# A change to a kernel

A Trainium2 kernel in Tile for eight cores. Each change is traced through the code before it is run; then its result is given, and at the end why.

## The inputs

From the reference program:

~~~python
D_MODEL = 1024
BATCH = 1
SEQ = 512
DEPTH = 1
N_Q_HEADS = 16
N_KV_HEADS = 2
HEAD_DIM = 64
Q_PER_KV = N_Q_HEADS // N_KV_HEADS
WINDOW = 128
BLOCK = 128
ROPE_THETA = 500000.0
ROPE_DIM = HEAD_DIM // 4
ATTN_W = N_Q_HEADS * HEAD_DIM
KV_W = N_KV_HEADS * HEAD_DIM
CONV_CH = D_MODEL
CONV_WIDTH = 31
D_FF = 2816
PLE_DIM = 256
EPS = 1e-6
NEG_INF = -1e30
SPLIT_SIZES = (ATTN_W, KV_W, KV_W, 2 * CONV_CH, 2 * D_MODEL)
D_IN = sum(SPLIT_SIZES)
kernel_name = "hybrid_swa_sink_conformer_conv_macaron_ple"
_drawn_inputs = setup_float32
def setup_float32(seed: int = 0) -> dict:
    key = jax.random.key(0)
    ks = jax.random.split(key, 32)
    def nrm(k, shape, scale):
        return jax.random.normal(k, shape, jnp.float32) * scale
    def gain(k, shape):
        return 1.0 + 0.05 * jax.random.normal(k, shape, jnp.float32)
    L = DEPTH
    return {
        "x": nrm(ks[0], (BATCH, SEQ, D_MODEL), 1.0),
        "p": nrm(ks[1], (DEPTH, BATCH, SEQ, PLE_DIM), 1.0),
        "ffn1_norm": gain(ks[2], (L, D_MODEL)),
        "ffn1_wgu": nrm(ks[3], (L, D_MODEL, 2 * D_FF), D_MODEL ** -0.5),
        "ffn1_wdown": nrm(ks[4], (L, D_FF, D_MODEL), D_FF ** -0.5),
        "mix_norm": gain(ks[5], (L, D_MODEL)),
        "w_in": nrm(ks[6], (L, D_MODEL, D_IN), D_MODEL ** -0.5),
        "q_norm": gain(ks[7], (L, HEAD_DIM)),
        "k_norm": gain(ks[8], (L, HEAD_DIM)),
        "sinks": nrm(ks[9], (L, N_Q_HEADS), 0.5),
        "attn_proj": nrm(ks[10], (L, ATTN_W, D_MODEL), ATTN_W ** -0.5),
        "dw_w": nrm(ks[11], (L, CONV_WIDTH, CONV_CH), CONV_WIDTH ** -0.5),
        "dw_b": nrm(ks[12], (L, CONV_CH), 0.02),
        "conv_ln_g": gain(ks[13], (L, CONV_CH)),
        "conv_ln_b": nrm(ks[14], (L, CONV_CH), 0.02),
        "conv_proj": nrm(ks[15], (L, CONV_CH, D_MODEL), CONV_CH ** -0.5),
        "w_out": nrm(ks[16], (L, D_MODEL, D_MODEL), D_MODEL ** -0.5),
        "ffn2_norm": gain(ks[17], (L, D_MODEL)),
        "ffn2_wgu": nrm(ks[18], (L, D_MODEL, 2 * D_FF), D_MODEL ** -0.5),
        "ffn2_wdown": nrm(ks[19], (L, D_FF, D_MODEL), D_FF ** -0.5),
        "ple_proj": nrm(ks[20], (L, PLE_DIM, D_MODEL), PLE_DIM ** -0.5),
        "ple_norm": gain(ks[21], (L, D_MODEL)),
        "ple_gate_norm": gain(ks[22], (L, D_MODEL)),
        "ple_gate_w": nrm(ks[23], (L, D_MODEL, D_MODEL), D_MODEL ** -0.5),
    }
def setup_float32(seed=0):
    import zlib
    import numpy as np
    out = dict(_drawn_inputs(seed))
    spreads = {}
    factors = {'ffn1_norm': 2.785,
     'mix_norm': 2.999,
     'q_norm': 8.0,
     'k_norm': 8.0,
     'sinks': 59.437,
     'dw_b': 4.876,
     'conv_ln_g': 3.26,
     'conv_ln_b': 8.0,
     'ffn2_norm': 3.318,
     'ple_gate_norm': 53.808,
     'ple_norm': 8.0}
    for name, (base, spread) in spreads.items():
        noise = np.random.default_rng([zlib.crc32(name.encode()), seed]).standard_normal(out[name].shape)
        drawn = base * np.exp(spread * noise) if base else spread * noise
        out[name] = __import__('jax').numpy.asarray(drawn.astype(out[name].dtype))
    for name, factor in factors.items():
        out[name] = (out[name] * factor).astype(out[name].dtype)
    return out
def setup_inputs():
    return {k: jnp.asarray(v).astype(jnp.bfloat16) for k, v in setup_float32(0).items()}
~~~

## The kernel

This version passes the check below. Parts that the changes do not touch are left out, as marked.

~~~python
import ml_dtypes
import numpy as np
import concourse.bass as bass
from concourse import mybir
BF = mybir.dt.bfloat16
F32 = mybir.dt.float32
FH = mybir.dt.float16
I32 = mybir.dt.int32
AF = mybir.ActivationFunctionType
OP = mybir.AluOpType
AX = mybir.AxisListType
NCORE = 8
S = 512
D = 1024
KB = 8
FF = 2816
FS = FF // NCORE
MB = [128, 128, 96]
NCH = 2
# ... lines 20 to 25 stand in the diff
        "ffn1_wdown": (None, AW, None),
        "ffn2_wdown": (None, AW, None),
        "dw_w": (None, None, AW),
        "dw_b": (None, AW),
        "sinks": (None, AW),
    }
def _consts():
    q = np.arange(128)[:, None]
    kj = np.arange(256)[None, :]
    delta = q + 128 - kj
    valid = (delta >= 0) & (delta < 128)
    mask = np.where(valid, 0.0, -1e30)
    mask0 = np.where(valid & (kj >= 128), 0.0, -1e30)
# ... lines 39 to 45 left out
def kernel(tc, ins, outs):
    nc = tc.nc
    out = outs[0]
    V, A, P, T = nc.vector, nc.scalar, nc.gpsimd, nc.tensor
    cb_np, cs_np = _consts()
    cb_d = nc.inline_tensor(cb_np, name="cst_b")
    cs_d = nc.inline_tensor(cs_np, name="cst_f")
    with (
        tc.sbuf_pool(name="wts", bufs=1) as W,
        tc.sbuf_pool(name="act", bufs=1) as X,
        tc.sbuf_pool(name="tmp", bufs=1) as Y,
        tc.psum_pool(name="pmm", bufs=4) as PM,
        tc.psum_pool(name="psm", bufs=1) as PS,
        tc.psum_pool(name="ptr", bufs=2) as PT,
    ):
        def rx(name, shape, dt=FH):
            return [X.tile(shape, dt, name=f"{name}{h}") for h in range(NCH)]
        r1 = rx("r1_", [128, NCORE, KB * TS])
        g1 = rx("g1_", [128, NCORE, KB * TS])
# ... lines 65 to 73 stand in the diff
                inc = cc.remote_dma_broadcast_einops(dst[:], src[:], remote_sem=sem, **kw)
                cc.wait_inc(sem, inc, acquire=[dst[:]])
            def a2a(dst, src):
                exch(dst, src, rearrange="R p S f -> S p R f")
            def ag(dst, src):
                exch(dst, src, repeat="R p f -> S p R f")
            cb = W.tile([128, 640], BF, name="cb")
            cs = W.tile([128, 4, 2, 16], F32, name="cs")
            vecs = W.tile([80, 128], BF, name="vecs")
            g3b = W.tile([128, 3, 64], BF, name="g3b")
            snk = W.tile([128, 2], BF, name="snk")
# ... lines 85 to 91 stand in the diff
            wmx = W.tile([128, KB, 768], BF, name="wmx")
            wap = W.tile([128, KB, D], BF, name="wap")
            wcp = W.tile([128, KB, D], BF, name="wcp")
            wou = W.tile([128, KB, D], BF, name="wou")
            wgu2 = wgu1
            wd2 = wd1
            wpp = W.tile([128, 2, D], BF, name="wpp")
            wgt = xw
            warm = W.tile([128, 1], F32, name="warm")
            V.memset(warm[:], 0.0)
            A.activation(warm[:], warm[:], AF.Tanh)
# ... lines 103 to 108 stand in the diff
                sy.dma_start(out=xs[:, t, :], in_=xr[:, t, :])
            pid = sy.partition_id()
            nrow = 0
            vrow = {}
            for nm, n in (("dw_b", 1), ("mix_norm", 8), ("ffn2_norm", 8), ("ple_gate_norm", 8),
                          ("ple_norm", 8), ("conv_ln_g", 8), ("conv_ln_b", 8)):
                P.dma_start(out=vecs[nrow:nrow + n, :], in_=ins[nm][0, :].rearrange("(k p) -> k p", p=128))
                vrow[nm] = nrow
                nrow += n
            vec_rows = nrow
            dww = W.tile([31, 128], BF, name="dww")
            P.dma_start(out=dww[:], in_=ins["dw_w"][0, :, :])
            P.dma_start(out=cb[:, 128:640], in_=cb_d[:, 128:640])
            P.dma_start(out=cs[:].rearrange("p a b c -> p (a b c)"), in_=cs_d[:, :])
            for i, nm in enumerate(("q_norm", "q_norm", "k_norm")):
                P.dma_start(out=g3b[:, i, :], in_=ins[nm][0, :].partition_broadcast(128))
            P.dma_start(out=snk[:], in_=ins["sinks"][0, :].partition_broadcast(128))
            def hold(dma, ins_after):
                if ins_after is not None:
# ... lines 128 to 130 left out
            def load_gu(wt, src, after=None):
                v = src[0].rearrange("(k p) f -> p k f", p=128)
                for half in range(2):
                    for o in range(2):
                        hold(sy.dma_start(
                            out=wt[:, 4 * half:4 * half + 4, o * FS:(o + 1) * FS],
                            in_=v[:, 4 * half:4 * half + 4, bass.ds(pid * FS + o * FF, FS)]), after)
            def load_dn(wt, src, after=None):
                hold(sy.dma_start(out=wt[:, 0:2, :], in_=src[0, 0:256, :].rearrange("(i p) f -> p i f", p=128)), after)
# ... lines 140 to 162 left out
            identh = W.tile([128, 128], FH, name="identh")
# ... lines 164 to 190 left out
            def vec(nm):
                return vt[:, vrow[nm]:vrow[nm] + 8]
            def bc(v, n):
                return v.unsqueeze(2).to_broadcast([128, v.shape[1], n])
# ... lines 195 to 209 left out
            def rsq(ms, n, tag, fill=()):
                fill = iter(fill)
                def slot():
                    for f in fill:
                        f()
                        break
                y = Y.tile([128, n], F32, name="yy", tag="yy" + tag)
                a = Y.tile([128, n], F32, name="aa", tag="aa" + tag)
                t = Y.tile([128, n], F32, name="tt", tag="tt" + tag)
                V.tensor_scalar(y[:].bitcast(I32), ms.bitcast(I32), -0.5, float(0x5F3759DF), OP.mult, OP.add)
                slot()
                V.tensor_tensor(a[:], y[:], y[:], OP.mult)
                slot()
                V.tensor_tensor(t[:], a[:], ms, OP.mult)
                slot()
                V.tensor_scalar(a[:], t[:], 0.37524651, -1.25158828, OP.mult, OP.add)
                slot()
                V.tensor_tensor(a[:], a[:], t[:], OP.mult)
                for f in fill:
                    f()
                V.scalar_tensor_tensor(y[:], a[:], 1.87634259, y[:], OP.add, OP.mult)
                return y
            def addeps(ss, n, scale, tag):
                ms = Y.tile([128, n], F32, name="ms", tag="ms" + tag)
                V.tensor_scalar(ms[:], ss, scale, EPS, OP.mult, OP.add)
                return ms[:]
            def sumsq(sq, n):
                pn = PS.tile([128, n], F32, name="pn", tag="sm")
                T.matmul(pn[:], onef[:], epsf[:, 0:n], start=True, stop=False)
# ... lines 239 to 251 stand in the diff
                ss = Y.tile([128, 2], F32, name="ss", tag="ss")
                for i in range(2):
                    t = 2 * h + i
                    jk = Y.tile([128, D], BF, name="jk", tag="k2", bufs=4)
                    if i == 0:
                        A.activation(jk[:], xs[:, t, :], AF.Square, accum_out=ss[:, i:i + 1])
                    else:
                        V.scalar_tensor_tensor(jk[:], xs[:, t, :], 1.0, xs[:, t, :], OP.mult, OP.mult, accum_out=ss[:, i:i + 1])
                rs = rsq(addeps(ss[:], 2, 1.0 / D, "p"), 2, "p")
                for i in range(2):
                    t = 2 * h + i
                    xn = Y.tile([128, D], FH, name="xn", tag="k2", bufs=4)
                    V.tensor_scalar(xn[:], xs[:, t, :], rs[:, i:i + 1], None, OP.mult)
                    xnd[t] = xn
            def prepT(t):
                pt = PT.tile([128, KB, 128], FH, name="pt", tag="tr")
                for k in range(KB):
                    T.transpose(pt[:, k, :], xnd[t][:, 128 * k:128 * k + 128], identh[:])
                o = xnT[:, :, 128 * t:128 * t + 128]
                V.tensor_tensor(o[:, 0:5], pt[:, 0:5], bc(vt1[:, 0:5], 128), OP.mult)
                for k in range(5, 8):
                    A.activation(o[:, k], pt[:, k], AF.Copy, scale=vt1[:, k:k + 1])
            def prep_own():
                pt = PT.tile([128, KB, NCH * TS], BF, name="pto", tag="tr")
                for k in range(KB):
                    T.transpose(pt[:, k, :], xo[:, 128 * k:128 * k + 128], ident[0:NCH * TS, 0:NCH * TS])
                A.copy(xres[:].rearrange("p h k t -> p k h t"), pt[:].rearrange("p k (h t) -> p k h t", h=NCH))
            ats = {}
# ... lines 280 to 303 stand in the diff
                for f in range(0, KB, 2):
                    pd = PM.tile([128, 2, CT], F32, name="pd", tag="mm")
                    for j in range(2):
                        c = (f + j) * 128
                        for i, m in enumerate(MB):
                            T.matmul(pd[:, j, :], wd[0:m, i, c:c + 128], at[0:m, i, :], start=(i == 0), stop=(i == 2))
                    src = pd[:].rearrange("p j (r t) -> p j r t", t=TS)
                    if f == KB - 2:
                        V.tensor_copy(sv[:, f, :, :], src[:, 0])
                        A.copy(sv[:, f + 1, :, :], src[:, 1])
                    elif f % 4 == 0:
# ... lines 315 to 320 stand in the diff
                t2 = Y.tile([128, 2, KB * TS], FH, name="t2", tag="k1", bufs=5)
                t3 = Y.tile([128, KB * TS], F32, name="t3", tag="k1", bufs=5)
                xv = xres[:, h].rearrange("p k t -> p (k t)")
                return [lambda: V.tensor_tensor(t1[:], rcv[:, 0:4, :], rcv[:, 4:8, :], OP.add),
                        lambda: V.tensor_tensor(t2[:], t1[:, 0:2, :], t1[:, 2:4, :], OP.add),
                        lambda: V.tensor_tensor(t3[:], t2[:, 0, :], t2[:, 1, :], OP.add),
                        lambda: V.scalar_tensor_tensor(xv, t3[:], 0.25, xv, OP.mult, OP.add)]
            def fold(rcv, h):
                return [f() for f in folds(rcv, h)][0]
            def pfold(rcv, h):
                pf = PS.tile([128, KB * TS], F32, name="pf", tag="sm")
                for r in range(NCORE):
# ... lines 333 to 346 stand in the diff
                pq = PM.tile([128, 2, CT], F32, name="pq", tag="mm")
                for t in range(2):
# ... lines 349 to 354 stand in the diff
                ss = Y.tile([128, 6], F32, name="ssq", tag="ssq")
                V.tensor_reduce(ss[:].rearrange("p (a b) -> p a b", a=2), sq[:].rearrange("p a (b d) -> p a b d", d=64), AX.X, OP.add)
                zn = Y.tile([128, 2, 3, 64], F32, name="zn", tag="zn")
                V.tensor_tensor(zn[:].rearrange("p a b d -> p a (b d)"), pq[:, :, 0:192],
# ... lines 359 to 365 stand in the diff
                V.tensor_tensor(zf, zf, rs[:].unsqueeze(2).to_broadcast([128, 6, 64]), OP.mult)
                qk = Y.tile([128, 2, 4, 64], FH, name="qk", tag="k1", bufs=5)
                ra = Y.tile([128, 2, 3, 16], F32, name="ra", tag="ra")
                rb = Y.tile([128, 2, 3, 16], F32, name="rb", tag="rb")
                cst = cs[:, 2 * h:2 * h + 2]
                V.tensor_tensor(ra[:], zn[:, :, :, 0:16], cst[:, :, 0, :].unsqueeze(2).to_broadcast([128, 2, 3, 16]), OP.mult)
                for a_, b_ in ((0, 8), (8, 0)):
                    V.tensor_tensor(rb[:, :, :, a_:a_ + 8], zn[:, :, :, b_:b_ + 8],
                                    cst[:, :, 1, a_:a_ + 8].unsqueeze(2).to_broadcast([128, 2, 3, 8]), OP.mult)
                V.tensor_tensor(qk[:, :, 0:3, 0:16], ra[:], rb[:], OP.add)
                P.tensor_copy(qk[:, :, 0:3, 16:64], zn[:, :, :, 16:64])
                P.tensor_copy(qk[:, :, 3, :], qk[:, :, 2, :])
                st[h]["qk"] = qk
            def mixU(h):
                gv = st[h]["gv"]
                pu = PM.tile([128, 2, CT], F32, name="pu", tag="mm")
# ... lines 382 to 388 stand in the diff
                gv, mv = st[h]["gv"], st[h]["mv"]
                for o in range(2):
# ... lines 391 to 397 stand in the diff
            def mixT(h):
                qk = st[h]["qk"]
                pt = PT.tile([128, 4, 128], FH, name="pqk", tag="tr")
                for t in range(2):
                    T.transpose(pt[:, t, :], qk[:, t, 0:2, :].rearrange("p a d -> p (a d)"), identh[:])
                    T.transpose(pt[:, 2 + t, :], qk[:, t, 2:4, :].rearrange("p a d -> p (a d)"), identh[:])
                qT = Y.tile([128, 2, 128], FH, name="qT", tag="qT")
                V.tensor_copy(qT[:], pt[:, 0:2, :])
                c0 = 128 + CT * h
                for i in range(2):
                    A.copy(kT[i][64 * i:64 * i + 64, c0:c0 + CT].rearrange("p (t q) -> p t q", t=2), pt[64 * i:64 * i + 64, 2:4, :])
                st[h]["qT"] = qT
            def mixS(h):
                qT = st[h]["qT"]
                mx = Y.tile([128, 2, 2], F32, name="mx", tag="mx")
                nm = Y.tile([128, 2, 2], F32, name="nm", tag="nm")
                es = Y.tile([128, 2, 2], F32, name="es", tag="es")
                ls = Y.tile([128, 2, 2], F32, name="ls", tag="ls")
                pr = Y.tile([128, 4, 256], BF, name="pr", tag="k2", bufs=4)
                pss = []
                for hd in range(2):
                    ps = PM.tile([128, 2, 256], F32, name="ps", tag="mm")
                    pss.append(ps)
                    for n in range(2):
                        T.matmul(ps[:, n, :], ident, mask0 if (h == 0 and n == 0) else mask, start=True, stop=False)
                        T.matmul(ps[:, n, :], qT[:, n, :], kT[hd][:, (2 * h + n) * 128:(2 * h + n) * 128 + 256], start=False, stop=True)
                for hd in range(2):
                    V.tensor_reduce(mx[:, hd, :], pss[hd][:], AX.X, OP.max)
                    V.scalar_tensor_tensor(nm[:, hd, :], mx[:, hd, :], -1.0, nsnf[:, hd, :], OP.mult, OP.min)
                    V.tensor_tensor(es[:, hd, :], snf[:, hd, :], nm[:, hd, :], OP.add)
                    for n in range(2):
                        A.activation(pr[:, 2 * hd + n, :], pss[hd][:, n, :], AF.Exp, bias=nm[:, hd, n:n + 1], accum_out=ls[:, hd, n:n + 1])
                A.activation(es[:], es[:], AF.Exp)
                st[h].update(ls=ls, es=es)
                st[h]["pr"] = pr
            def conv(h, j0, j1):
                if j0 == 0:
                    st[h]["pc"] = PS.tile([128, CT], F32, name="pc", tag="pc", bufs=1)
                pc, mv = st[h]["pc"], st[h]["mv"]
                for j in range(j0, j1):
                    T.matmul(pc[:], diag[:, j, :], ub[:, CT * h + j:CT * h + j + CT], start=(j == 0), stop=(j == 30))
# ... lines 439 to 466 stand in the diff
                    for k in range(KB):
                        T.matmul(ps[:, f, :], w[:, k, 128 * f:128 * f + 128], rhs(k), start=(k == 0), stop=(k == KB - 1))
            def postA(h):
                d = st[h]
                m = d["m"] = mr[h][:].rearrange("p r (s t) -> p r s t", t=TS)
                pn = PS.tile([128, TS], F32, name="pmu", tag="sm")
                for k in range(KB):
                    mm = T.matmul(pn[:], rmean[:], m[:, k, 1, :], start=(k == 0), stop=(k == KB - 1))
                mu = Y.tile([128, TS], F32, name="mu", tag="mu")
                V.tensor_copy(mu[:], pn[:])
                yc = Y.tile([128, KB, TS], F32, name="yc", tag="k1", bufs=5)
                V.tensor_tensor(yc[:], m[:, :, 1, :], mu[:].unsqueeze(1).to_broadcast([128, KB, TS]), OP.subtract)
                sq = Y.tile([128, KB, TS], BF, name="sqy", tag="sqy")
                A.activation(sq[:], yc[:], AF.Square)
                yg = Y.tile([128, KB, TS], F32, name="yg", tag="k1", bufs=5)
                P.tensor_tensor(yg[:], yc[:], bc(vec("conv_ln_g"), TS), OP.mult)
                d.update(sq=sq, yg=yg)
                return mm
            def postB(h):
                d = st[h]
                d["pa"] = PM.tile([128, KB, TS], F32, name="pa", tag="mm")
                sqmm(d["pa"], wap, lambda k: d["m"][:, k, 0, :])
                m1 = d["m1"] = Y.tile([128, KB, TS], BF, name="m1", tag="m1")
                return lambda: V.tensor_tensor(m1[:], d["pa"][:], d["m"][:, :, 2, :], OP.mult)
            def postV(h, fill=()):
                d = st[h]
                yg = d["yg"]
                rs = rsq(sumsq(d["sq"], TS), TS, f"r{TS}", fill)
                V.tensor_tensor(yg[:], yg[:], rs[:].unsqueeze(1).to_broadcast([128, KB, TS]), OP.mult)
                V.tensor_tensor(yg[:], yg[:], bc(vec("conv_ln_b"), TS), OP.add)
                th = Y.tile([128, KB, TS], F32, name="thy", tag="k1", bufs=5)
                A.activation(th[:], yg[:], AF.Tanh, scale=0.5)
                sT = d["sT"] = Y.tile([128, KB, TS], BF, name="sT", tag="sT")
                V.scalar_tensor_tensor(sT[:], th[:], 1.0, yg[:], OP.add, OP.mult)
            def postC(h):
                d = st[h]
                pcv = PM.tile([128, KB, TS], F32, name="pcv", tag="mm")
                sqmm(pcv, wcp, lambda k: d["sT"][:, k, :])
                m2 = Y.tile([128, KB, TS], F32, name="m2", tag="k1", bufs=5)
                V.scalar_tensor_tensor(m2[:], pcv[:], 0.5, d["m"][:, :, 3, :], OP.mult, OP.mult)
                mg = d["mg"] = Y.tile([128, KB, TS], BF, name="mg", tag="mg")
                V.tensor_tensor(mg[:], d["m1"][:], m2[:], OP.add)
            def postX(h):
                px = PM.tile([128, KB, TS], F32, name="px", tag="mm")
# ... lines 511 to 635 stand in the diff
~~~

## The check

Each version is built for the chip and then run in the instruction-level simulator with its race detector on. The run must end, and the outputs must be finite and agree with the reference within bounds. A version can fail by a data race, a semaphore race, a deadlock, NaN or inf, wrong values, a read of memory that it has not written, or a refusal by the build. The simulator fills memory that was never written with NaN and refuses most reads of bytes that still belong to an earlier tile. Tile gives a tile its slot at its first write; tiles of one tag take their slots in the order in which the code first writes them, while other ready work may be reordered; a deadlock over slots is found when the kernel is built.

## Change 1, to the kernel above

~~~diff
--- before.py
+++ after.py
@@ -20,6 +20,7 @@
 CT = S // NCH
 TS = CT // NCORE
 EPS = 1e-6
+NWARM = 22
 AW = ("core_a", "core_b", "hbm")
 def input_shard_spec():
     return {
@@ -65,9 +66,10 @@
         mr = rx("mr_", [128, NCORE, 4 * TS], BF)
         g2 = rx("g2_", [128, NCORE, KB * TS])
         r2 = rx("r2_", [128, NCORE, KB * TS])
-        fr = rx("fr_", [128, NCORE, 256], BF)
-        shared = [t[:] for l in (r1, g1, mr, g2, r2, fr) for t in l]
-        with tc.collective(replica_groups=[list(range(NCORE))], shared_outs=shared, sems=6 * NCH) as cc:
+        frt = rx("fr_", [128, NCORE, 256], BF)
+        fr = [frt[i // 2][64 * (i % 2):64 * (i % 2) + 64, :, :] for i in range(2 * NCH)]
+        shared = [t[:] for l in (r1, g1, mr, g2, r2, frt) for t in l]
+        with tc.collective(replica_groups=[list(range(NCORE))], shared_outs=shared, sems=5 * NCH + 4) as cc:
             free_sems = list(cc.sems)
             def exch(dst, src, **kw):
                 sem = free_sems.pop(0)
@@ -85,7 +87,7 @@
             xw = X.tile([128, KB, D], BF, name="xw")
             xs = xw[:, 0:4, :]
             xnT = xw[:, 4:8, :].rearrange("p a (b s) -> p (a b) s", s=S).bitcast(FH)
-            xo = X.tile([NCH * TS, D], BF, name="xo")
+            xo = X.tile([NCH * TS, D], BF, name="xo", tag="xoer")
             pown = X.tile([NCH * TS, 256], BF, name="pown")
             wgu1 = W.tile([128, KB, 2 * FS], BF, name="wgu1")
             wd1 = W.tile([128, 3, D], BF, name="wd1")
@@ -103,6 +105,11 @@
             A.dma_start(out=cb[:, 0:128], in_=cb_d[:, 0:128])
             v1 = W.tile([8, 128], BF, name="v1")
             A.dma_start(out=v1[:], in_=ins["ffn1_norm"][0, :].rearrange("(k p) -> k p", p=128))
+            wz = W.tile([128, 256], BF, name="wz")
+            V.memset(wz[:], 0.0)
+            wp = PT.tile([128, 256], F32, name="wp", tag="tr")
+            for _ in range(NWARM):
+                T.matmul(wp[:], wz[:, 0:128], wz[:], start=True, stop=True)
             sy = nc.sync
             xr = ins["x"][0].rearrange("(t p) f -> p t f", p=128)
             for t in range(2):
@@ -239,13 +246,32 @@
                 for k in range(KB):
                     T.matmul(pn[:], ones[:], sq[:, k, :], start=False, stop=(k == KB - 1))
                 return pn[:]
-            def rms_T(xT, nm, n, outt, fill=()):
-                sq = Y.tile([128, KB, n], BF, name="sq", tag=f"sq{n}")
-                A.activation(sq[:], xT, AF.Square)
-                xg = Y.tile([128, KB, n], F32, name="xg", tag=f"xg{n}" if n != TS else "k1", bufs=1 if n != TS else 5)
-                P.tensor_tensor(xg[:], xT, bc(vec(nm), n), OP.mult)
-                rs = rsq(sumsq(sq, n), n, f"r{n}", fill)
-                V.tensor_tensor(outt, xg[:], rs[:].unsqueeze(1).to_broadcast([128, KB, n]), OP.mult)
+            class Norm:
+                def __init__(self, xT, nm, n):
+                    self.xT, self.nm, self.n = xT, nm, n
+                def sq(self, xg=None, eng=None):
+                    n = self.n
+                    self.q = Y.tile([128, KB, n], BF, name="sq", tag=f"sq{n}", bufs=2 if n == TS else 1)
+                    A.activation(self.q[:], self.xT, AF.Square)
+                    if xg is None:
+                        xg = Y.tile([128, KB, n], F32, name="xg", tag="k2" if n != TS else "k1", bufs=4 if n != TS else 5)
+                    self.xg = xg
+                    (eng or P).tensor_tensor(xg[:], self.xT, bc(vec(self.nm), n), OP.mult)
+                    return self
+                def mm(self):
+                    self.pn = sumsq(self.q, self.n)
+                    return self
+                def rs(self, fill=()):
+                    self.r = rsq(self.pn, self.n, f"r{self.n}", fill)
+                    self.rb = self.r[:].unsqueeze(1).to_broadcast([128, KB, self.n])
+                    return self
+                def out(self, outt):
+                    V.tensor_tensor(outt, self.xg[:], self.rb, OP.mult)
+                def ag(self, dst, fill=()):
+                    self.rs(fill)
+                    hs = Y.tile([128, KB * TS], FH, name="hs", tag="hs")
+                    self.out(hs[:].rearrange("p (t k) -> p k t", k=KB))
+                    ag(dst, hs)
             xres = X.tile([128, NCH, KB, TS], F32, name="xres")
             xnd = {}
             def prepN(h):
@@ -280,24 +306,28 @@
             firsts = {}
             def first_of(*key):
                 return firsts[key]
-            def gu(key, wgu, rhs, i, mid=None):
+            def gu(key, wgu, rhs, i, mid=None, defer=False):
                 if i == 0:
                     ats[key] = Y.tile([128, 3, CT], FH, name="at", tag="at", bufs=2)
                 at, m = ats[key], MB[i]
-                pg = PM.tile([128, 2, CT], F32, name="pg", tag="mm")
-                th = Y.tile([128, CT], F32, name="th", tag="th", bufs=2)
+                pgs = [PM.tile([128, CT], F32, name="pg", tag="mm") for _ in range(2)]
+                th = Y.tile([128, CT], F32, name="th", tag="th", bufs=3)
                 for o in range(2):
                     for k in range(KB):
                         c = o * FS + i * 128
-                        mm = T.matmul(pg[0:m, o, :], wgu[:, k, c:c + m], rhs(k), start=(k == 0), stop=(k == KB - 1))
+                        mm = T.matmul(pgs[o][0:m, :], wgu[:, k, c:c + m], rhs(k), start=(k == 0), stop=(k == KB - 1))
                         firsts.setdefault(key, mm)
                     if o == 0:
-                        A.activation(th[0:m, :], pg[0:m, 0, :], AF.Tanh, scale=0.5)
+                        A.activation(th[0:m, :], pgs[0][0:m, :], AF.Tanh, scale=0.5)
                         if mid is not None:
                             mid()
-                V.scalar_tensor_tensor(th[0:m, :], th[0:m, :], 1.0, pg[0:m, 0, :], OP.add, OP.mult)
-                V.tensor_tensor(at[0:m, i, :], th[0:m, :], pg[0:m, 1, :], OP.mult)
-            def down(key, wd, rcv):
+                post = [lambda: V.scalar_tensor_tensor(th[0:m, :], th[0:m, :], 1.0, pgs[0][0:m, :], OP.add, OP.mult),
+                        lambda: V.tensor_tensor(at[0:m, i, :], th[0:m, :], pgs[1][0:m, :], OP.mult)]
+                if defer:
+                    return post
+                for f in post:
+                    f()
+            def down(key, wd, rcv, fills={}):
                 at = ats[key]
                 snd = Y.tile([128, NCORE, KB * TS], FH, name="snd", tag="snd", bufs=2)
                 sv = snd[:].rearrange("p r (f t) -> p f r t", t=TS)
@@ -315,6 +345,8 @@
                         V.tensor_copy(sv[:, f:f + 2, :, :], src)
                     else:
                         A.copy(sv[:, f:f + 2, :, :], src)
+                    if f in fills:
+                        fills[f]()
                 a2a(rcv, snd)
             def folds(rcv, h):
                 t1 = Y.tile([128, 4, KB * TS], FH, name="t1", tag="k2", bufs=4)
@@ -333,14 +365,10 @@
                     T.matmul(pf[:], identh[:], rcv[:, r, :], start=(r == 0), stop=(r == NCORE - 1))
                 xv = xres[:, h].rearrange("p k t -> p (k t)")
                 V.scalar_tensor_tensor(xv, pf[:], 0.25, xv, OP.mult, OP.add)
-            def norm_ag(nm, h, dst, fill=()):
-                hs = Y.tile([128, KB * TS], FH, name="hs", tag="hs")
-                rms_T(xres[:, h], nm, TS, hs[:].rearrange("p (t k) -> p k t", k=KB), fill)
-                ag(dst, hs)
             def agv(g):
                 return g[:].rearrange("p r (t k) -> p k (r t)", k=KB)
             st = [dict() for _ in range(NCH)]
-            def mixA(h, fill=()):
+            def mixA0(h):
                 gv = agv(g1[h])
                 ms_ = Y.tile([128, NCORE, 4 * TS], BF, name="msn", tag="k2", bufs=4)
                 st[h].update(gv=gv, ms=ms_, mv=ms_[:].rearrange("p r (s t) -> p s r t", t=TS))
@@ -349,6 +377,10 @@
                     for k in range(KB):
                         mm = T.matmul(pq[:, t, :], gv[:, k, 128 * t:128 * t + 128], wmx[:, k, 0:256],
                                  start=(k == 0), stop=(k == KB - 1))
+                st[h]["pq"] = pq
+                return mm
+            def mixA1(h, fill=()):
+                pq = st[h]["pq"]
                 sq = Y.tile([128, 2, 192], F32, name="sqq", tag="sqq")
                 A.activation(sq[:], pq[:, :, 0:192], AF.Square)
                 A.copy(vs[:, 1 + 2 * h:3 + 2 * h, :], pq[:, :, 192:256])
@@ -359,7 +391,6 @@
                                 g3[:].rearrange("p b d -> p (b d)").unsqueeze(1).to_broadcast([128, 2, 192]), OP.mult)
                 ms = addeps(ss[:], 6, 1.0 / 64, "q")
                 st[h].update(zn=zn, rs=rsq(ms, 6, "q", fill))
-                return mm
             def mixB(h):
                 zn, rs = st[h]["zn"], st[h]["rs"]
                 zf = zn[:].rearrange("p a b d -> p (a b) d")
@@ -382,7 +413,10 @@
                 for o in range(2):
                     for k in range(KB):
                         T.matmul(pu[:, o, :], wmx[:, k, 256 + 128 * o:384 + 128 * o], gv[:, k, :], start=(k == 0), stop=(k == KB - 1))
-                th = Y.tile([128, CT], F32, name="thu", tag="th", bufs=2)
+                st[h]["pu"] = pu
+            def mixU1(h):
+                pu = st[h]["pu"]
+                th = Y.tile([128, CT], F32, name="thu", tag="th", bufs=3)
                 A.activation(th[:], pu[:, 1, :], AF.Tanh, scale=0.5)
                 V.scalar_tensor_tensor(ub[:, 30 + CT * h:30 + CT * h + CT], th[:], 1.0, pu[:, 0, :], OP.add, OP.mult)
             def mixG(h):
@@ -391,7 +425,7 @@
                     pg = PM.tile([128, CT], F32, name="pgt", tag="mm")
                     for k in range(KB):
                         T.matmul(pg[:], wmx[:, k, 512 + 128 * o:640 + 128 * o], gv[:, k, :], start=(k == 0), stop=(k == KB - 1))
-                    tg = Y.tile([128, CT], F32, name="tg", tag="th", bufs=2)
+                    tg = Y.tile([128, CT], F32, name="tg", tag="th", bufs=3)
                     A.activation(tg[:], pg[:], AF.Tanh, scale=0.5)
                     V.tensor_scalar(mv[:, 2 + o, :, :], tg[:].rearrange("p (r t) -> p r t", t=TS), 0.5, 0.5, OP.mult, OP.add)
                     yield
@@ -439,28 +473,34 @@
                 if j1 == 31:
                     A.activation(mv[:, 1, :, :], pc[:].rearrange("p (r t) -> p r t", t=TS), AF.Identity,
                                  bias=vt[:, vrow["dw_b"]:vrow["dw_b"] + 1])
-            def mixP(h):
-                pr, mv, ms_ = st[h]["pr"], st[h]["mv"], st[h]["ms"]
+            def mixP1(h):
                 ls, es = st[h]["ls"], st[h]["es"]
                 rd = Y.tile([128, 2, 2], F32, name="rd", tag="rd")
                 V.tensor_tensor(ls[:], ls[:], es[:], OP.add)
                 V.reciprocal(rd[:], ls[:])
                 dg = Y.tile([128, 4, 128], FH, name="dg", tag="k1", bufs=5)
+                for i in range(4):
+                    V.tensor_scalar(dg[:, i, :], identh[:], rd[:, i // 2, i % 2:i % 2 + 1], None, OP.mult)
+                st[h]["dg"] = dg
+            def mixP2(h):
+                pr, dg = st[h]["pr"], st[h]["dg"]
                 pp = [PM.tile([128, 4, 128], F32, name="pp", tag="mm") for _ in range(2)]
                 for i in range(4):
-                    V.tensor_scalar(dg[:, i, :], identh[:], rd[:, i // 2, i % 2:i % 2 + 1], None, OP.mult)
                     for b in range(2):
                         T.matmul(pp[i // 2][:, 2 * (i % 2) + b, :], pr[:, i, 128 * b:128 * b + 128], dg[:, i, :], start=True, stop=True)
                 pT = Y.tile([128, 8, 128], BF, name="pT", tag="k2", bufs=4)
+                st[h]["pT"] = pT
                 V.tensor_copy(pT[:, 0:4, :], pp[0][:])
                 A.copy(pT[:, 4:8, :], pp[1][:])
+            def mixP3(h):
+                pT, mv, ms_ = st[h]["pT"], st[h]["mv"], st[h]["ms"]
                 po = PS.tile([128, CT], F32, name="po", tag="sm")
                 for hd in range(2):
                     for n in range(2):
                         for b in range(2):
                             T.matmul(po[64 * hd:64 * hd + 64, 128 * n:128 * n + 128], vs[:, 2 * h + n + b, :],
                                      pT[:, 2 * (2 * hd + n) + b, :], start=(b == 0), stop=(b == 1))
-                V.tensor_copy(mv[:, 0, :, :], po[:].rearrange("p (r t) -> p r t", t=TS))
+                A.copy(mv[:, 0, :, :], po[:].rearrange("p (r t) -> p r t", t=TS))
                 a2a(mr[h], ms_)
             def sqmm(ps, w, rhs):
                 for f in range(KB):
@@ -511,125 +551,184 @@
                 sqmm(px, wou, lambda k: st[h]["mg"][:, k, :])
                 V.tensor_tensor(xres[:, h], px[:], xres[:, h], OP.add)
             eT = X.tile([128, KB, NCH * TS], F32, name="eT")
-            def ple():
+            pl = {}
+            def ple1():
                 n = NCH * TS
                 pt = PT.tile([128, 2, n], BF, name="ptp", tag="tr")
                 for k in range(2):
                     T.transpose(pt[:, k, :], pown[:, 128 * k:128 * k + 128], ident[0:n, 0:n])
-                pTt = Y.tile([128, 2, n], BF, name="pTt", tag="pTt")
-                V.tensor_copy(pTt[:], pt[:])
+                pl["t"] = Y.tile([128, 2, n], BF, name="pTt", tag="pTt")
+                V.tensor_copy(pl["t"][:], pt[:])
+            def ple2():
+                n = NCH * TS
                 pe = PM.tile([128, KB, n], F32, name="pe", tag="mm")
                 for f in range(KB):
                     for k in range(2):
-                        T.matmul(pe[:, f, :], wpp[:, k, 128 * f:128 * f + 128], pTt[:, k, :], start=(k == 0), stop=(k == 1))
-                er = X.tile([128, KB, n], F32, name="er")
-                V.tensor_copy(er[:], pe[:])
-                rms_T(er[:], "ple_norm", n, eT[:])
-            def finA(h, fill=()):
-                hs = st[h]["hg"] = Y.tile([128, KB, TS], FH, name="hg", tag="hg")
-                rms_T(xres[:, h], "ple_gate_norm", TS, hs[:], fill)
-            def finB(h):
-                hs = st[h]["hg"]
-                pg = PM.tile([128, KB, TS], F32, name="pgg", tag="mm")
-                sqmm(pg, wgt, lambda k: hs[:, k, :])
-                th = Y.tile([128, KB, TS], F32, name="thg", tag="k1", bufs=5)
-                A.activation(th[:], pg[:], AF.Tanh, scale=0.5)
-                V.scalar_tensor_tensor(th[:], th[:], 1.0, eT[:, :, TS * h:TS * h + TS], OP.add, OP.mult)
-                ot = Y.tile([128, KB, TS], BF, name="ot", tag="ot")
-                V.scalar_tensor_tensor(ot[:], th[:], 0.5, xres[:, h], OP.mult, OP.add)
+                        T.matmul(pe[:, f, :], wpp[:, k, 128 * f:128 * f + 128], pl["t"][:, k, :], start=(k == 0), stop=(k == 1))
+                er = pl["er"] = X.tile([128, KB, n], F32, name="er", tag="xoer")
+                A.copy(er[:], pe[:])
+                pl["n"] = Norm(er[:], "ple_norm", n)
+            def ple3():
+                pl["n"].rs().out(eT[:])
+                V.tensor_scalar(eT[:], eT[:], 0.5, None, OP.mult)
+            def finS(h, eng):
+                d = st[h]
+                xgf = Y.tile([128, KB, TS], BF, name="xgf", tag="xgf")
+                d["fn"] = Norm(xres[:, h], "ple_gate_norm", TS).sq(xgf, eng)
+            def finM(h):
+                d = st[h]
+                d["pgg"] = []
+                for c in range(2):
+                    pg = PM.tile([128, 4, TS], F32, name="pgg", tag="mm")
+                    for f in range(4):
+                        for k in range(KB):
+                            T.matmul(pg[:, f, :], wgt[:, k, 512 * c + 128 * f:512 * c + 128 * f + 128], d["fn"].xg[:, k, :],
+                                     start=(k == 0), stop=(k == KB - 1))
+                    d["pgg"].append(pg)
+            def finB(h, c):
+                d = st[h]
+                rb = d["fn"].r[:].unsqueeze(1).to_broadcast([128, 4, TS])
+                z = Y.tile([128, 4, TS], F32, name="zg", tag="zg", bufs=2)
+                V.tensor_tensor(z[:], d["pgg"][c][:], rb, OP.mult)
+                A.activation(z[:], z[:], AF.Tanh, scale=0.5)
+                V.scalar_tensor_tensor(z[:], z[:], 1.0, eT[:, 4 * c:4 * c + 4, TS * h:TS * h + TS], OP.add, OP.mult)
+                ot = Y.tile([128, 4, TS], BF, name="ot", tag="ot", bufs=2)
+                V.tensor_tensor(ot[:], z[:], xres[:, h, 4 * c:4 * c + 4, :], OP.add)
+                d["ot", c] = ot
+            def finC(h, c):
+                ot = st[h]["ot", c]
                 pt = PT.tile([128, 256], BF, name="ptf", tag="tr")
-                for k in range(KB):
-                    q = TS * (k // 2)
+                p0 = 64 * c
+                for k in range(4):
+                    q = p0 + TS * (k // 2)
                     T.transpose(pt[q:q + TS, 128 * (k % 2):128 * (k % 2) + 128], ot[:, k, :], ident, tile_position=(0, q))
-                fs = Y.tile([128, 256], BF, name="fs", tag="fs")
-                V.tensor_copy(fs[:], pt[:])
-                ag(fr[h], fs)
-                for q in range(4):
-                    sy.dma_start(out=out[0, CT * h:CT * h + CT, 256 * q:256 * q + 256].rearrange("(r t) f -> t r f", t=TS),
-                                 in_=fr[h][TS * q:TS * q + TS, :, :])
+                fs = Y.tile([128, 256], BF, name="fs", tag="fs", bufs=2)
+                if c == 0:
+                    V.tensor_copy(fs[p0:p0 + 64, :], pt[p0:p0 + 64, :])
+                else:
+                    A.copy(fs[p0:p0 + 64, :], pt[p0:p0 + 64, :])
+                ag(fr[2 * h + c], fs[p0:p0 + 64, :])
+            def finD(h, c):
+                for q in range(2):
+                    col = 512 * c + 256 * q
+                    sy.dma_start(out=out[0, CT * h:CT * h + CT, col:col + 256].rearrange("(r t) f -> t r f", t=TS),
+                                 in_=fr[2 * h + c][TS * q:TS * q + TS, :, :])
             def xn(h):
                 return lambda k: xnT[:, k, CT * h:CT * h + CT]
             ET = mybir.EngineType
             with tc.manual_schedule():
-                gu1 = lambda h, i, mid=None: gu(("a", h), wgu1, xn(h), i, mid)
+                gu1 = lambda h, i, **kw: gu(("a", h), wgu1, xn(h), i, **kw)
                 prepN(0)
                 prepT(0)
                 prepT(1)
                 gu1(0, 0)
                 prepN(1)
                 gu1(0, 1)
-                prepT(2)
+                gu1(0, 2)
                 consts2()
-                gu1(0, 2)
-                prepT(3)
                 prep_own()
-                down(("a", 0), wd1, r1[0])
+                down(("a", 0), wd1, r1[0], {2: lambda: prepT(2), 4: lambda: prepT(3)})
                 consts3()
                 gu1(1, 0)
+                ple1()
                 f = fold(r1[0], 0)
                 load_sq(wcp, ins["conv_proj"], (0, 2), f)
                 gu1(1, 1)
-                gu1(1, 2, lambda: norm_ag("mix_norm", 0, g1[0]))
+                n0 = Norm(xres[:, 0], "mix_norm", TS).sq()
+                d = gu1(1, 2, mid=n0.mm, defer=True)
+                n0.ag(g1[0])
+                for f in d:
+                    f()
+                ple2()
                 down(("a", 1), wd1, r1[1])
                 fl = folds(r1[1], 1)
                 fi = []
-                mixA(0, [lambda: fi.append(fl[0]())] + fl[1:3])
+                mixA0(0)
+                mixU(0)
+                mixA1(0, [lambda: fi.append(fl[0]())])
                 load_sq(wcp, ins["conv_proj"], (4, 6), fi[0])
-                mixU(0)
+                mixU1(0)
+                fl[1]()
+                mixB(0)
+                fl[2]()
                 fl[3]()
-                mixB(0)
-                g = mixG(0)
-                next(g)
-                norm_ag("mix_norm", 1, g1[1])
-                next(g)
+                n1 = Norm(xres[:, 1], "mix_norm", TS).sq()
+                for _ in mixG(0):
+                    pass
                 conv(0, 0, 8)
                 mixT(0)
+                n1.mm()
                 conv(0, 8, 16)
+                n1.ag(g1[1])
                 mixS(0)
                 conv(0, 16, 31)
-                mm = mixA(1)
+                mixP1(0)
+                mm = mixA0(1)
                 load_sq(wou, ins["w_out"], (0, 2), mm)
-                mixP(0)
+                mixP2(0)
                 mixU(1)
+                mixP3(0)
+                mixA1(1)
+                mixU1(1)
                 mixB(1)
-                g = mixG(1)
-                next(g)
+                for _ in mixG(1):
+                    pass
+                conv(1, 0, 8)
                 mm = postA(0)
                 load_sq(wou, ins["w_out"], (4, 6), mm)
                 load_gu(wgu1, ins["ffn2_wgu"], mm)
                 load_dn(wd1, ins["ffn2_wdown"], mm)
-                next(g)
                 mixT(1)
                 f = postB(0)
                 postV(0, [f])
-                conv(1, 0, 8)
                 mixS(1)
                 conv(1, 8, 20)
                 postC(0)
                 conv(1, 20, 31)
                 postX(0)
-                mixP(1)
-                norm_ag("ffn2_norm", 0, g2[0])
-                ple()
+                n2 = Norm(xres[:, 0], "ffn2_norm", TS).sq()
+                mixP1(1)
+                mixP2(1)
+                n2.mm()
+                mixP3(1)
+                n2.ag(g2[0])
                 postA(1)
                 f = postB(1)
                 g2v = [agv(g) for g in g2]
-                gu2 = lambda h, i, mid=None: gu(("b", h), wgu1, lambda k: g2v[h][:, k, :], i, mid)
+                gu2 = lambda h, i, **kw: gu(("b", h), wgu1, lambda k: g2v[h][:, k, :], i, **kw)
                 postV(1, [f])
+                pl["n"].sq().mm()
                 gu2(0, 0)
+                ple3()
                 load_sq(wgt, ins["ple_gate_w"], (0, 2), first_of("b", 0))
-                postC(1)
-                gu2(0, 1)
+                gu2(0, 1, mid=lambda: postC(1))
                 postX(1)
-                gu2(0, 2, lambda: norm_ag("ffn2_norm", 1, g2[1]))
+                n2 = Norm(xres[:, 1], "ffn2_norm", TS).sq()
+                d = gu2(0, 2, mid=n2.mm, defer=True)
+                n2.ag(g2[1])
+                for f in d:
+                    f()
                 down(("b", 0), wd1, r2[0])
                 gu2(1, 0)
                 load_sq(wgt, ins["ple_gate_w"], (4, 6), first_of("b", 1))
+                gu2(1, 1)
                 fold(r2[0], 0)
-                gu2(1, 1)
-                gu2(1, 2, lambda: finA(0))
-                down(("b", 1), wd1, r2[1])
-                finB(0)
+                finS(0, P)
+                gu2(1, 2, mid=lambda: st[0]["fn"].mm())
+                st[0]["fn"].rs()
+                finM(0)
+                finB(0, 0)
+                finB(0, 1)
+                down(("b", 1), wd1, r2[1], {2: lambda: finC(0, 0), 4: lambda: finC(0, 1)})
                 pfold(r2[1], 1)
-                finA(1)
-                finB(1)
+                finS(1, V)
+                st[1]["fn"].mm()
+                finM(1)
+                st[1]["fn"].rs()
+                finB(1, 0)
+                finB(1, 1)
+                finC(1, 0)
+                finC(1, 1)
+                for h in range(NCH):
+                    for c in range(2):
+                        finD(h, c)
~~~

### Trace

1. Hunks in order.
   - `NWARM = 22`; `frt`/`fr` become four half-partition views; `sems=5 * NCH + 4`.
   - `xo` takes tag "xoer"; `wz` and `wp` (tag tr) feed warm-up matmuls.
   - `rms_T` becomes class `Norm`: sq32 has two slots, and the n=64 xg moves to k2.
   - `gu` gets two PM tiles, three th slots and `defer`; `down` gets `fills`.
   - mixA, mixU and mixP are split. The po copy moves from V to A.
   - `ple` is split, with `er` under "xoer" and `eT` halved.
   - The final stage is split by column half c (xgf, zg, ot, fs).
   - The schedule is reordered.

2. Semaphores. `exch` pops one per call. r1, g1, mr, g2 and r2 take two each, so 10; `ag(fr[2 * h + c], ...)` runs four times. 10+4 = 14, and `5 * 2 + 4` is 14. Each exchange keeps its own semaphore.

3. Do the final exchange halves meet? CT=256, TS=32. For h=0, c=1, `fr[1]` is `frt[0][64:128]`, and the source is `fs[64:128, :]`. The transposes use q = 64, 64, 96, 96 for k = 0..3, columns 0, 128, 0, 128. `finD` with c=1, q=1 reads rows 32..63 of the view, partitions 96..127, into columns 768..1023. Those rows hold feature blocks 6 and 7, which are columns 768..1023. For h=1, c=0 the view is `frt[1][0:64]`. Only the written 64 partitions of `pt` and `fs` are read, so no NaN enters.

4. Final arithmetic. Before: `(tanh+1)*eT*0.5 + xres`. Now `ple3` multiplies eT by 0.5 and `finB` adds xres, the same value. `finM` multiplies the unscaled `xg` by wgt and `finB` applies `rb` afterwards. The factor is per token, and the token is the free index of pgg, so it commutes with the contraction over k. The new rounding is bf16 on xgf instead of fp16 on hg. ple_gate_norm is scaled by 53.8, so the logit error is around 0.06 and matters only where the gate is not saturated. That is small, though the check's bounds are not printed.

5. "xoer". xo is 1024 bf16 = 2048 bytes; er is 8*64*4 = 2048 bytes. The last printed read of xo is in `prep_own`, before `down(("a", 0), ...)`; er is first written in `ple2`, after gu1(1,2). er is written whole by `A.copy(er[:], pe[:])` before `pl["n"].sq()`. pown and wpp loads stand in omitted lines; no load of them appears in the printed schedule after the new uses.

6. PSUM space. PM 4, sm 1, pc 1, tr 2: eight banks. pg is 1 KiB, pgg 512 bytes, pe 2048 bytes, wp 1 KiB. Every tile fits one bank. The warm-up `wp` is written only by T, after V's memset of wz; nothing reads it, and the next tr tiles follow on T.

7. PM pressure. In `gu2(0, 1, mid=lambda: postC(1))`, pgs[0] is written, then pcv, then pgs[1]: three live. At `mixA0(1)` pq is held, then pp twice, then pu: four, and the pp pair is evacuated at once by V and A. In `gu1(1, 2, defer=True)` two pg tiles wait through `n0.ag`, which needs no PM tile. After `finM(0)` both pgg tiles are consumed before `down`. No first write exceeds four without an earlier releasing reader.

8. k1 (five slots) and k2 (four). k1 around half 1: qk, yc and yg live; mixT(1) frees qk; thy and m2 come later. Then n2's xg and dg coexist, and n2.ag reads xg before postA(1). k2 sequence: t1, t1, ms0, pr0, pT0, ms1, pr1, pT1, ple xg, t1; at most three live at once. At the start, jk, jk and two xn are followed by prepN(1)'s set, whose slots prepT(0) and prepT(1) free first. th has three slots and at most two users open.

9. The single sm slot now spans `mm` to `rs`. Does another sm tile get its first write in between?
   - n0: only matmuls of pgs[1]. n1: `conv(0, 8, 16)`, on pc. ple: gu2(0,0). fn of half 0: the rest of gu2(1,2). fn of half 1: finM(1). None uses sm.
   - n2 of half 0: `n2.mm()`, `mixP3(1)`, `n2.ag(g2[0])`. `mixP3` has `po = PS.tile(..., tag="sm")`, so po must wait until V has read pn in a line written later.

10. Is that a cycle? po's first matmul on T waits for the release of pn, which waits for `V.tensor_tensor(t[:], a[:], ms, ...)`, the last read of pn. That read needs pn's matmuls (already issued on T), y and a on V, and V's earlier work. V's last earlier work is `V.tensor_copy(pT[:, 0:4, :], pp[0][:])`, fed by T matmuls before pn. The reader of po is now `A.copy(mv[:, 0, :, :], po[:]...)`, on A, so V is not held behind po. The Square of n2 is on A before that copy, xg on P is before the exchange, and `n2.ag` has an empty fill. V therefore runs through, frees the slot, and po goes on. This needs V's work to advance past a waiting T instruction, as separate engines do; a `manual_schedule` enforcing one global order would block, but no printed line says it does.

11. Data order of moved blocks.
    - `mixU1` writes ub before conv; conv(0,30) reads columns 30..285, exactly what half 0 wrote (30..285).
    - `mixA1(0)` runs its fill once in rsq's first slot, so `fi[0]` exists before `load_sq`.
    - mv slices 2, 3 (mixG), 1 (conv) and 0 (A copy) are all written before each a2a. mixP3(0) reads vs 0..2 before mixA1(1) writes 3..4.
    - prepT(2) and prepT(3), as fills at f=2 and f=4, precede gu1(1,0).
    - conv(1,0,8) takes pc after conv(0)'s Identity activation.

12. Engine legality. P reads only SBUF; in `Norm.sq` that is xres, er, vec. Growth: wz 512, th 1024, sq32 512, xgf 512, zg 1024, fs 512 bytes; removed: xg64 2048, er 2048, hg 512. The net is smaller.

13. Weighing. The riskiest new access is po taking pn's sm slot before pn's readers in code order; the move of po's copy to A, leaving V free to read pn, closes it. The residual risk is a build deadlock there, then the bf16 rounding of xgf. The forecast is a pass.

Verdict before the run: it passes the check (chance of passing: 77 in 100).

### Result

The version passed the check.

## Why change 1 passed

A near version deadlocked:

~~~text
concourse.bass_interp.DeadlockException: Deadlock detected!
Tile pmu_1340 (needed by I-1341, InstMatmult from kernel.py::514) is waiting for a slot of tag 'sm' of pool 'psm' (bufs=1); all of that tag's slots are held by pn_1330.
If the tiles on a line above must be live at the same time, raise bufs= for their tag or give some of them another tag.
Core 0, ins I-1342, InstMatmult from kernel.py::514 deadlocked waiting for instruction I-1341, InstMatmult from kernel.py::514 to start in instruction I-1342
Core 0, ins I-1343, InstMatmult from kernel.py::514 deadlocked waiting for instruction I-1342, InstMatmult from kernel.py::514 to start in instruction I-1343
[cut]
~~~

From that version to this one:

~~~diff
--- before.py
+++ after.py
@@ -693,5 +693,4 @@
                 mixP3(1)
                 n2.ag(g2[0])
-                pl["n"].sq().mm()
                 postA(1)
                 f = postB(1)
@@ -699,4 +698,5 @@
                 gu2 = lambda h, i, **kw: gu(("b", h), wgu1, lambda k: g2v[h][:, k, :], i, **kw)
                 postV(1, [f])
+                pl["n"].sq().mm()
                 gu2(0, 0)
                 ple3()
~~~

The place that could most easily have broken is the one-slot PSUM tag "sm". `Norm` now splits the matmuls, in `self.pn = sumsq(self.q, self.n)`, from their reads in `rsq`, so any "sm" tile first written between them needs a slot that is still held.

In the near version `pl["n"].sq().mm()` stands before `postA(1)`, while its reader `ple3()` comes later. The message says pmu waits for 'sm' with bufs=1, held by `pn_1330`; that is the ple tile, because the pn of n2 must already have been released for po, whose first write comes between the two. `V.tensor_copy(mu[:], pn[:])` waits for pmu's matmuls, and the `rsq` of `ple3()` stands behind that copy on Vector, so the slot is never freed.

Here the call follows `postV(1, [f])`. Only `gu2(0, 0)`, which uses PM tiles, stands between it and `ple3()`, so no "sm" tile is requested.

The other risky pair, po of `mixP3(1)` between `n2.mm()` and `n2.ag(g2[0])`, holds because po is read by `A.copy(mv[:, 0, :, :], ...)`. Vector is free to read pn and release the slot.

The rule is in the check's text and the message: tiles of one tag are first written in code order, and a slot must be released first.

On a chip. No chip run of this version is shown, and a pass in the simulator leaves that open.

The trace in hindsight. The forecast was right. Steps 9 and 10 decided it: step 9 finds that only gu2(0,0) lies between the ple tile's matmuls and reads, and step 10 closes the po case by engine. Step by step: step 8 credits too much to `prepT(0)` and `prepT(1)`, which free only the two xn slots; nothing reads jk, so its two slots are free once the squares that write them are done. Recounted: 14 semaphores; eight PSUM banks; SBUF growth 4096 bytes against 4608 removed. Step 9's list omits `n2` of half 1, where only the matmuls of pgs[1] intervene, so its conclusion stands. Step 4's 0.06 logit error is a guess, and step 5 rests on left-out loads of pown and wpp. The pass settles step 10's doubt over `manual_schedule`, since a deadlock over slots is found when the kernel is built, and step 4's over the bounds in the simulator only.

To carry over. When a change splits the write of a one-slot PSUM tile from its reads, list every tile of that tag first written in between, and check whether the old tile's reader stands behind work that needs the new one.
